# A change to a kernel

A Trainium2 kernel in raw Bass. Each change is traced through the code before it is run; then its result is given, and at the end why.

## The inputs

From the reference program:

~~~python
D_MODEL = 1024
BATCH = 1
SEQ = 256
DEPTH = 2
GRID_W = 64
CTX_LEN = 256
N_MIXERS = 3
CHUNK = 64
EPS = 1e-6
ALPHA = (2 * DEPTH) ** 0.25
BETA = (8 * DEPTH) ** -0.25
M_INNER = 2 * D_MODEL
M_HEADS = 4
M_DV = M_INNER // M_HEADS
M_DQK = M_DV // 2
M_CONV = 3
A_HEADS = 8
A_QLORA = 384
A_KVLORA = 256
A_DNOPE = 128
A_DROPE = 64
A_DV = 128
ROPE_BASE = 10000.0
Q_BLOCK = 128
G_HEADS = 4
G_DK = D_MODEL // (2 * G_HEADS)
G_DV = D_MODEL // G_HEADS
G_RANK = 16
G_TAU = 16.0
FFN_DIM = 2816
FFN_CONV = 3
D_MIX = D_MODEL
N_MIXERS_2 = 4
GROUP_W = D_MIX // N_MIXERS_2
N_PARTS = 10
D_IN = N_PARTS * GROUP_W
CONV_A_K = 31
DIFF_HEADS = 4
DIFF_DQK = GROUP_W // (2 * DIFF_HEADS)
DIFF_DV = 2 * DIFF_DQK
ROPE_HALF = DIFF_DQK // 2
CHUNK_2 = 128
SG_GROUPS = 4
SG_DIM = GROUP_W // SG_GROUPS
CONV_D_K = 3
D_FF = 4 * D_MODEL
_drawn_inputs = setup_inputs
def setup_inputs(seed=0):
    out = dict(first_inputs(seed))
    for name, value in second_inputs(seed + 1).items():
        if name != "x":
            out[name + "_2"] = value
    return out
def setup_inputs(seed=0):
    import zlib
    import numpy as np
    out = dict(_drawn_inputs(seed))
    spreads = {}
    factors = {'ada_b': 3.916,
     'ffn_conv_b': 8.0,
     'm_conv_b': 6.625,
     'm_norm_g': 8.0,
     'a_w_dq': 8.0,
     'a_q_norm': 8.0,
     'a_w_uq': 8.0,
     'a_w_dkv': 4.399,
     'a_kv_norm': 8.0,
     'a_w_ukv': 3.143,
     'a_w_out': 4.073,
     'conv_a_b_2': 8.0,
     'ln_a_g_2': 7.239,
     'ln_a_b_2': 64.0,
     'lam_q1_2': 3.938,
     'lam_k1_2': 5.672,
     'lam_q2_2': 8.0,
     'lam_k2_2': 8.0,
     'subln_g_2': 7.194,
     'sg_ln_g_2': 7.737,
     'sg_ln_b_2': 64.0,
     'sg_b_2': 7.562,
     'norm2_g_2': 3.477}
    for name, (base, spread) in spreads.items():
        noise = np.random.default_rng([zlib.crc32(name.encode()), seed]).standard_normal(out[name].shape)
        drawn = base * np.exp(spread * noise) if base else spread * noise
        out[name] = jnp.asarray(drawn.astype(out[name].dtype))
    for name, factor in factors.items():
        out[name] = (out[name] * factor).astype(out[name].dtype)
    return out
~~~

## The kernel

This version passes the check below. Parts that the changes do not touch are left out, as marked.

~~~python
import math
from contextlib import ExitStack
import numpy as np
import concourse.bass as bass
from concourse import mybir
F32 = mybir.dt.float32
F32R = mybir.dt.float32r
ALU = mybir.AluOpType
ACT = mybir.ActivationFunctionType
AX_X = mybir.AxisListType.X
P = 128
D = 1024
DT = D // P
CTX = 256
T = 512
LAT = slice(CTX, T)
# ... lines 17 to 19 left out
FFN_T = 22
MLA_H = 8
RING = 4
BANKS = 4
# ... lines 24 to 30 left out
DIFF_SCALE = 32 ** -0.5
# ... lines 32 to 36 left out
def halves(full):
    return [(slice(0, CTX), 1), (LAT, 0)] if full else [(LAT, 0)]
def rng(full):
    return slice(0, T) if full else LAT
# ... lines 41 to 49 left out
        self.order = order or range(row0, row0 + k_tiles)
        self.chunks = [list(range(k, min(k + self.kc, k_tiles))) for k in range(0, k_tiles, self.kc)]
        self.nch = len(self.chunks)
        self.tpg = 4 if token_major else self.width // P
        self.n_tiles = self.tpg * len(groups)
Z_TILES = ((2, 0), (2, 1), (0, 0), (1, 0), (0, 1), (1, 1), (6, 0), (6, 1), (7, 0), (7, 1), (8, 0), (8, 1), (9, 0), (9, 1),
           (5, 0), (5, 1))
Y_ORDER = (2, 6, 7, 4, 5, 0, 1, 3)
TURN_AT = ((3, 4, 5, 6, 7, 8, 9, 10, 11, 12, 13, 14), (4, 6, 7, 9, 10, 12, 13, 14))
SCORE_AT = tuple((2,) + at[:-1] for at in TURN_AT)
GROUP_SUM_AT = (11, 12)
# ... lines 61 to 70 stand in the diff
    out += [Linear("up", "m_w_up", 8, g256(8), freed_by="dve"),
            Linear("v", "m_w_v", 16, [span(i * 512, width=512) for i in range(4)], token_major=True, kc=2),
            Linear("qk", "m_w_qk", 16, g256(8)),
            Linear("og", "m_w_og", 8, [span(i * 512, width=512) for i in range(4)], token_major=True, kc=2),
            Linear("mout", "m_w_out", 16, g256(4), freed_by="dve")]
    def ffn(tag, layer, full):
        for half in range(2):
            fs = range(11 * half, 11 * half + 11)
            out.append(Linear(f"{tag}in{half}", ("ffn_w_in", layer), 8,
                              [np.concatenate([span(f * P), span(FFN_T * P + f * P)]) for f in fs],
# ... lines 81 to 131 left out
LIN, PHASES, UNITS, TILES, ADA_MACS = plan()
# ... lines 133 to 147 left out
    at, out = 0, {}
# ... lines 149 to 154 left out
VEC2_SPEC = [("ada_b_2", 96), ("norm1_g_2", 16), ("norm2_g_2", 16), ("conv_a_w_2", 124), ("conv_a_b_2", 4),
# ... lines 156 to 158 left out
V2, NV2 = columns(VEC2_SPEC)
def w_span(b):
    return (b * CTX, b * CTX + CTX) if b < 2 else (T + (b - 2) * T, T + (b - 1) * T)
def score_span(b):
    return (0, slice(b * CTX, (b + 1) * CTX)) if b < 2 else (b - 1, slice(0, T))
# ... lines 164 to 166 left out
def two_stacks(nc, A):
    with ExitStack() as ctx:
# ... lines 169 to 171 left out
        def sem(name):
            if name not in sems:
                sems[name] = ctx.enter_context(nc.semaphore(name))
            return sems[name]
# ... lines 176 to 193 left out
        X = xv[:, 0:8 * T].rearrange("p (t n) -> p t n", n=T)
        TMP = xv[:, 8 * T:16 * T].rearrange("p (t n) -> p t n", n=T)
        V = xv[:, :].rearrange("p (s e) -> p s e", e=4 * T)
        MEAN, RSTD = TMP[:, 6], TMP[:, 7]
# ... lines 198 to 210 left out
        MT = wgt[:, :].rearrange("p (t n) -> p t n", n=T)
# ... lines 212 to 235 left out
        with ExitStack() as st:
            vec2 = sb("vec2", [P, NV2], F32, st)
# ... lines 238 to 256 left out
            with ExitStack() as inner:
                z = sb("z", [P, 20, T], F32, inner)
                glu = sb("glu", [P, 2, 2, CTX + 30], F32, inner)
                conv = sb("conv", [P, 2, T], F32, inner)
# ... lines 261 to 272 left out
        def SQ(n):
            return TMP[:, 4 + n % 2]
        def scale_of(i, j):
            return TMP[:, 4 + i % 2, j * P:(j + 1) * P]
# ... lines 277 to 302 left out
        def _(pool):
# ... lines 304 to 309 left out
            last = LIN["qk"].u0 + 28
            for c in range(4):
                _, _, _, what, value = UNITS[last + c]
# ... lines 313 to 331 left out
            pool.wait_ge(sem("tile_done"), LIN["dkv"].t0)
            pool.dma_start(vec2[:], A["vec2"]).then_inc(sem("vec2_in"), 16)
            pool.dma_start(arope[:], A["arope"]).then_inc(sem("arope_in"), 16)
            pool.dma_start(arot[:], A["arot"]).then_inc(sem("arope_in"), 16)
            pool.wait_ge(sem("h_lo"), 8 * 3)
            pool.dma_start(X[:, :, 0:CTX], A["ctx2"]).then_inc(sem("ctx2_in"), 16)
            for l in range(2):
                pool.wait_ge(sem("tile_done"), LIN[f"kv{l}"].t0)
                for name, dst, src in (("drope", drope, A["drope"]), ("drot", drot, A["drot"]), ("sgw", sgw, A["sgw"][l])):
                    pool.dma_start(dst[:], src).then_inc(sem("mix_in"), 16)
# ... lines 342 to 347 stand in the diff
        def _(pe):
            nsq, ncall, nacc = [0], [0], [0]
            def first_modulation():
                pe.wait_ge(sem("crow_in0"), 16)
                for q in range(4):
                    mm = pe.matmul(PS[:, q, :], ones[0:1, :], cond_row[:, q * T:(q + 1) * T], start=True, stop=True)
                mm.then_inc(sem("crow_mm"), 1)
                for k in range(8):
                    pe.wait_ge(sem(f"ada0_in{k // 2}"), 16)
                    for half in range(2):
# ... lines 358 to 365 left out
            def linear(name, hi, lo, ready=(), each=None, behind=None, between=None):
# ... lines 367 to 370 left out
                for g in range(FRONT.get(name, 0), len(ph.groups)):
                    for c, ks in enumerate(ph.chunks):
# ... lines 373 to 375 left out
                        for m in range(ph.tpg):
# ... lines 377 to 380 left out
                            for kk, k in enumerate(ks):
                                if each and g == 0 and m == 0:
                                    pe.wait_ge(sem(each[0]), each[1] + k + 1)
                                if ph.token_major:
                                    at = slice(kk * ph.width, (kk + 1) * ph.width)
# ... lines 386 to 389 left out
                                else:
                                    at = slice(kk * ph.width + m * P, kk * ph.width + (m + 1) * P)
# ... lines 392 to 470 left out
            def gate_products():
                pe.wait_ge(sem("gate_wlo"), 1)
                for k in range(16):
                    w = slice(k * 16, (k + 1) * 16)
# ... lines 475 to 500 left out
            def gate_tile(h, b):
                ph, n = LIN["og"], 4 * h + b
                for c in range(4):
# ... lines 504 to 510 left out
                    for kk in range(2):
                        k, at = 2 * c + kk, slice(kk * T, (kk + 1) * T)
                        tok = slice(b * P, (b + 1) * P)
# ... lines 514 to 589 left out
            hl = (lambda k: h_hi[:, k, LAT], lambda k: h_lo[:, k, LAT])
            front(("dkv", "dkr"), *hx(True), ("h_lo", 16))
            sum_squares(2, 5, slice(0, T), ones[:], T)
            linear("dq", *hl)
            ckv_x = (lambda k: ckv_hi[:, k, :], lambda k: ckv_lo[:, k, :])
            sum_squares(3, 5, slice(0, CTX), ones[:], CTX)
# ... lines 596 to 601 left out
            for i in range(5):
                src = kr[:, LAT] if i == 4 else qr[:, i, :]
                pe.matmul(PS[:, 4 + i // 2, (i % 2) * CTX:(i % 2 + 1) * CTX], arot[:], src, start=True, stop=True)\
# ... lines 605 to 614 left out
            def mla_values(h):
# ... lines 616 to 618 left out
                for s in range(4):
                    mm = pe.matmul(PS[:, 2 + h % 2, 0:CTX], vm[:, s, h * P:(h + 1) * P],
                                   TMP[:, 2 + s // 2, (s % 2) * CTX:(s % 2 + 1) * CTX], start=(s == 0), stop=(s == 3))
                mm.then_inc(sem("att_o"), 1)
            mla_scores(0)
            for i in range(16):
# ... lines 625 to 629 left out
                for s in range(4):
                    mm = pe.transpose(PS[:, 4 + i % 2, s * P:(s + 1) * P], TMP[:, i % 2, s * P:(s + 1) * P], ident[:])
# ... lines 632 to 638 left out
            for l in range(2):
                full = l == 0
                if l == 0:
                    sum_squares(8, 5, slice(0, T), ones[:], T)
# ... lines 643 to 651 left out
                def z_tile(i):
                    g, m = divmod(i, 2)
                    pe.wait_ge(sem("free_act"), zp.free0 + i - 1)
                    for c in range(2):
                        u = zp.u0 + 2 * g + c
                        pe.wait_ge(sem("w_split"), u + 1)
                        for kk in range(4):
                            k, at = 4 * c + kk, slice(kk * zp.width + m * P, kk * zp.width + (m + 1) * P)
# ... lines 660 to 665 left out
                def sum_two(first, what):
                    for j in range(2):
                        pe.wait_ge(sem(what), 2 * l + j + 1)
                        mm = pe.matmul(PS[:, 4, r], ones[:], first(j), start=(j == 0), stop=(j == 1))
                    mm.then_inc(sem("xsum"), 1)
                def rotation_product(bank, part, i):
                    pe.matmul(PS[:, bank, part * CTX:(part + 1) * CTX], drot[:, 0, :], z[:, i, LAT], start=True, stop=True)\
# ... lines 673 to 729 left out
                def values(h):
# ... lines 731 to 733 left out
                    for c, nks in ([(slice(0, CTX), 2)] if full else []) + [(LAT, 4)]:
# ... lines 735 to 744 left out
                for i in range(16):
# ... lines 746 to 759 left out
                    if i == 10:
                        sum_squares(2, 5, r, ones[:], n)
                    if i == 11 and l == 0:
                        pe.wait_ge(sem("n2_xc"), 4 * l + 2)
                        group_sum(4)
                    if i == 12:
                        gate_turned()
                        if l == 1:
                            pe.wait_ge(sem("n2_xc"), 4 * l + 2)
                            group_sum(4)
                    if i == 13:
# ... lines 771 to 776 stand in the diff
                    if i in TURN_AT[l]:
                        at = TURN_AT[l].index(i)
                        turn(at)
                        if at and at % per_head == 0:
                            values(at // per_head - 1)
                values(3)
                sum_squares(2, 5, r, ones[:], n)
                pe.wait_ge(sem("ot"), 2 * l + 2)
                group_sum(6)
                item[0] += len(slots)
                y_hi, y_lo = (lambda p: z_hi(Y_ORDER[p])), (lambda p: z_lo(Y_ORDER[p]))
                def y_products(g, m, c):
# ... lines 789 to 794 left out
                    for kk in range(4):
                        p, at = 4 * c + kk, slice(kk * wo.width + m * P, kk * wo.width + (m + 1) * P)
# ... lines 797 to 812 left out
        def _(act):
# ... lines 814 to 850 left out
            for q in range(4):
                ins = act.activation(crow[:, q // 2, (q % 2) * T:(q % 2 + 1) * T], PS[:, q, :], ACT.Silu)
            ins.then_inc(sem("crow"), 1)
# ... lines 854 to 920 left out
            def decays(h):
                for i in range(8):
                    d, b = divmod(i, 4)
                    lo, hi = w_span(b)
                    first = P if (d, b) == (1, 1) else 0
# ... lines 926 to 930 left out
                    act.activation(WD[:, d, lo + first:hi], PS[:, 4 + d, first:hi - lo], ACT.Exp, bias=mneg[:, d, b, h:h + 1])\
# ... lines 932 to 984 left out
            def h_tiles(n_h, full, chunk, par):
                for t in range(8):
                    act.wait_ge(sem("h_made"), 8 * n_h + t + 1)
                    for i, (c, v) in enumerate(halves(full)):
                        ins = act.activation(h_hi[:, t, c], TMP[:, t % 4, c], ACT.Identity,
                                             bias=mod[:, par, 8 * chunk + t, v:v + 1])
                    ins.then_inc(sem("h_hi"), 1)
# ... lines 992 to 1001 left out
            def conv_ffn(tag, full, n):
                r = rng(full)
                for half in range(2):
                    ph = LIN[f"{tag}in{half}"]
                    split_to(ph.u0 + ph.nch + LEAD)
                    for f in range(11):
                        act.wait_ge(sem("free_dve"), ph.free0 + 2 * f + 1)
                        act.activation(TMP[:, 2 + f % 2, r], TMP[:, f % 2, r], ACT.Silu).then_inc(sem("sg"), 1)
                        split_to(ph.u0 + (f + 2) * ph.nch + LEAD)
                        act.wait_ge(sem("free_dve"), ph.free0 + 2 * f + 2)
                        act.activation(hid_hi[:, f, r], TMP[:, 4 + f % 2, r], ACT.Copy).then_inc(sem("hid_hi"), 1)
# ... lines 1013 to 1017 left out
            def mlp(tag, full):
                r = rng(full)
                for half in range(2):
                    ph = LIN[f"{tag}in{half}"]
                    base = hid0[tag] + 16 * half
                    def hi(i):
                        act.wait_ge(sem("prod"), base - 44 + i + 1)
                        act.activation(hid_hi[:, i, r], TMP[:, 4 + i % 2, r], ACT.Copy).then_inc(sem("hid_hi"), 1)
                    def relu(i, t):
# ... lines 1027 to 1029 left out
                        act.activation(TMP[:, i % 2, r], PS[:, t % BANKS, r], ACT.Relu).then_inc(sem("free_act"), 1)
# ... lines 1031 to 1041 left out
            for t in range(8):
                residual_bias(1, t, LAT, small[:, 32 + t:33 + t])
# ... lines 1044 to 1052 left out
            def c_hi(i):
                act.wait_ge(sem("c_made"), i + 1)
                dst, src = (ckv_hi[:, i, :], ckv[:, i, :]) if i < 2 else (cq_hi[:, i - 2, :], cq[:, i - 2, :])
                act.activation(dst, src, ACT.Copy).then_inc(sem("c_hi"), 1)
            phase("dkr", copy_to(lambda i: kr[:, :]))
            root(RSTD, 5, slice(0, T), CTX)
# ... lines 1059 to 1065 left out
            root(MEAN[:, 0:CTX], 5, slice(0, CTX), 3 * P)
# ... lines 1067 to 1071 left out
            def att_copy(i):
# ... lines 1073 to 1075 left out
                dst = TMP[:, 2:4, :].rearrange("p a (b q) -> p (a b) q", q=CTX)[:, :, (i % 2) * P:(i % 2 + 1) * P]
                act.activation(dst, PS[:, 4 + i % 2, :].rearrange("p (s q) -> p s q", s=4), ACT.Copy)\
                    .then_inc(sem("att_pt"), 1)
            def o_hi(h):
                act.wait_ge(sem("att_o"), h + 1)
                act.activation(h_hi[:, h, LAT], PS[:, 2 + h % 2, 0:CTX], ACT.Copy).then_inc(sem("o_hi"), 1)
            only_split("uqr")
            for i in range(16):
                act.wait_ge(sem("att_nb"), i + 1)
                c = 8 * (i % 2)
                act.activation(TMP[:, i % 2, :], PS[:, i % 2, :], ACT.Exp, bias=small[:, 8 + c:9 + c], scale=MLA_SCALE,
# ... lines 1087 to 1097 left out
            for t in range(8):
                residual_bias(3, t, LAT, vec1[:, V1["ln_b"] + 24 + t:V1["ln_b"] + 25 + t])
# ... lines 1100 to 1111 left out
            for l in range(2):
# ... lines 1113 to 1133 left out
                def exponentials(i):
# ... lines 1135 to 1137 left out
                    for x in range(len(blocks)):
                        for j in range(2):
                            e, cols = len(blocks) * j + x, slice(x * CTX, x * CTX + T // len(blocks))
                            ins = act.activation(probs[:, i % 2, j, cols], PS[:, 2 + j, cols], ACT.Exp, bias=small[:, c + 4 + e:c + 5 + e], scale=DIFF_SCALE,
                                                 accum_out=small[:, c + 8 + e:c + 9 + e])
                    ins.then_inc(sem("att_e"), 1)
                def first_scaled(i):
# ... lines 1145 to 1147 left out
                    for x in range(nb):
                        ap = probs[:, i % 2, 0, x * CTX:x * CTX + T // nb]
                        ins = act.activation(ap, ap, ACT.Identity, scale=small[:, c + 12 + x:c + 13 + x])
                    ins.then_inc(sem("att_sc"), 1)
# ... lines 1152 to 1158 left out
                def y_hi(p):
# ... lines 1160 to 1163 left out
                    act.activation(h_hi[:, Y_ORDER[p], r], TMP[:, p % 4, r], ACT.Copy).then_inc(sem("y_hi"), 1)
                for i in range(16):
# ... lines 1166 to 1188 left out
                    if i == 11:
                        for j in range(2):
                            act.wait_ge(sem("sv_n"), 2 * l + j + 1)
                            b = V2["sg_ln_b_2"] + 2 * l + j
                            act.activation(z[:, 12 + j, r], z[:, 12 + j, r], ACT.Identity, bias=vec2[:, b:b + 1])\
                                .then_inc(sem("sv_done"), 1)
                    if i == 12:
                        act.wait_ge(sem("st_t"), l + 1)
                        for k in (range(2) if full else range(1, 2)):
                            ins = act.activation(stok[:, 2 * k:2 * k + 2, :].rearrange("p s e -> p (s e)"),
                                                 PS[:, 4 + k, :], ACT.Copy)
                        ins.then_inc(sem("stok"), 1)
                    if i in TURN_AT[l]:
                        probs_copy(TURN_AT[l].index(i))
                    if i in SCORE_AT[l]:
                        at = SCORE_AT[l].index(i)
# ... lines 1205 to 1217 left out
                    if i == 14:
                        for j in range(2):
                            act.wait_ge(sem("n2_xc"), 4 * l + 2 + j + 1)
                            square(conv[:, j, r], n)
# ... lines 1222 to 1238 left out
                for j in range(2):
                    act.wait_ge(sem("conv_n"), 2 * l + j + 1)
                    g, b = V2["ln_a_g_2"] + 2 * l + j, V2["ln_a_b_2"] + 2 * l + j
                    act.wait_ge(sem("y_lo"), 8 * l + 2 + j)
                    act.activation(TMP[:, (5 + j) % 4, r], conv[:, j, r], ACT.Silu, bias=vec2[:, b:b + 1],
                                   scale=vec2[:, g:g + 1]).then_inc(sem("conv_y"), 1)
# ... lines 1245 to 1251 left out
            root(RSTD[:, LAT], 5, LAT, D, RMS_SUMS[8])
        @block.vector
        def _(dve):
# ... lines 1255 to 1280 left out
            def chained():
                chain[0] += 1
                return chain[0]
# ... lines 1284 to 1295 left out
            def mean(count, cols):
                nmean[0] += 1
                dve.wait_ge(sem("xsum"), nmean[0])
                dve.tensor_scalar(MEAN[:, cols], PS[:, 4, cols], 1.0 / count, None, ALU.mult).then_inc(sem("dve_chain"), 1)
                dve.wait_ge(sem("dve_chain"), chained())
            def modulation(layer, lo, hi, nv=2, gains=()):
                par = layer % 2
                vec, at = (vec1, V1["ada_b"]) if layer < 2 else (vec2, V2["ada_b_2"])
# ... lines 1304 to 1312 left out
                dve.tensor_tensor(mod[:, par, lo:hi, 0:nv], sums, bias, ALU.add).then_inc(sem("mod_read"), 1)
                nmod[0] += 1
                dve.wait_ge(sem("mod_read"), nmod[0])
                for chunk in (1, 4):
                    if lo <= 8 * chunk < hi:
                        scale = mod[:, par, 8 * chunk:8 * chunk + 8, 0:nv]
                        dve.tensor_scalar(scale, scale, 1.0, None, ALU.add).then_inc(sem("dve_chain"), 1)
                        dve.wait_ge(sem("dve_chain"), chained())
                        if gains:
                            g = gains[chunk // 3]
                            gain = vec2[:, g:g + 8].rearrange("p (m v) -> p m v", v=1).broadcast_to([P, 8, nv])
                            dve.tensor_tensor(scale, scale, gain, ALU.mult).then_inc(sem("dve_chain"), 1)
                            dve.wait_ge(sem("dve_chain"), chained())
            def affine(par, chunk, col, nv):
                scale, shift = (mod[:, par, 8 * c:8 * c + 8, 0:nv] for c in (chunk + 1, chunk))
                gain, bias = (vec1[:, V1[name] + col:V1[name] + col + 8] for name in ("ln_g", "ln_b"))
                wide = lambda v: v.rearrange("p (m v) -> p m v", v=1).broadcast_to([P, 8, nv])
                part = small[:, 24:24 + 8 * nv].rearrange("p (m v) -> p m v", v=nv)
                for out, a, b, op in ((part, scale, wide(bias), ALU.mult), (shift, shift, part, ALU.add),
                                      (scale, scale, wide(gain), ALU.mult)):
                    dve.tensor_tensor(out, a, b, op).then_inc(sem("dve_chain"), 1)
                    dve.wait_ge(sem("dve_chain"), chained())
                for at, v in ((24, gain), (32, bias)):
                    dve.tensor_scalar(small[:, at:at + 8], v, ALPHA, None, ALU.mult).then_inc(sem("dve_chain"), 1)
                    dve.wait_ge(sem("dve_chain"), chained())
# ... lines 1338 to 1358 left out
            for t in range(8):
                if t % 4 == 0:
                    dve.wait_ge(sem(f"x0_in{t // 4}"), 16)
                for c, v in halves(True):
                    ins = dve.tensor_scalar(MT[:, t, c], MT[:, t, c], scalar(0, 1, t, v), scalar(0, 0, t, v), ALU.mult, ALU.add)
                ins.then_inc(sem("h_made"), 1)
# ... lines 1365 to 1372 left out
            def conv3(dst, src, taps, bias=None, last=None):
                d, s = segments(dst), segments(src)
                if bias is not None:
                    dve.tensor_scalar(dst, src, taps[1], bias, ALU.mult, ALU.add).then_inc(sem("dve_chain"), 1)
                    dve.wait_ge(sem("dve_chain"), chained())
                else:
                    dve.tensor_scalar(dst, src, taps[1], None, ALU.mult).then_inc(sem("dve_chain"), 1)
                    dve.wait_ge(sem("dve_chain"), chained())
                dve.scalar_tensor_tensor(out=d[:, :, 1:], in0=s[:, :, 0:CTX - 1], scalar=taps[0], in1=d[:, :, 1:],
                                         op0=ALU.mult, op1=ALU.add).then_inc(sem("dve_chain"), 1)
                dve.wait_ge(sem("dve_chain"), chained())
                ins = dve.scalar_tensor_tensor(out=d[:, :, 0:CTX - 1], in0=s[:, :, 1:], scalar=taps[2],
                                               in1=d[:, :, 0:CTX - 1], op0=ALU.mult, op1=ALU.add)
                if last:
                    ins.then_inc(sem(last), 1)
                else:
                    ins.then_inc(sem("dve_chain"), 1)
                    dve.wait_ge(sem("dve_chain"), chained())
            def col(vec, at):
                return vec[:, at:at + 1]
            def up(i, t):
# ... lines 1394 to 1401 left out
                taps = [col(vec1, V1["m_conv_w"] + 16 * k + i) for k in range(3)]
                conv3(MT[:, i % 4, :], PS[:, b, :], taps, col(vec1, V1["m_conv_b"] + i), last="free_dve")
# ... lines 1404 to 1417 left out
            def forget_gates():
                for q in range(4):
                    dve.wait_ge(sem("gate_rows"), q + 1)
                    dve.tensor_scalar(gates[:, q, :], PS[0:4, 4 + q, :], small[0:4, q:q + 1], None, ALU.add)\
                        .then_inc(sem("gate_pre"), 1)
                dve.wait_ge(sem("gate_pre"), 4)
                dve.tensor_scalar(gates[:, 4:6, :], gates[:, 2:4, :], -1.0, None, ALU.mult).then_inc(sem("dve_chain"), 1)
                dve.wait_ge(sem("dve_chain"), chained())
                dve.tensor_tensor(gates[:, 4:6, :], gates[:, 4:6, :], gates[:, 2:4, :], ALU.min).then_inc(sem("gate_neg"), 1)
            def gate_sums():
                dve.wait_ge(sem("gate_ln"), 1)
                dve.tensor_scalar(gates[:, 2:4, :], gates[:, 2:4, :], 0.0, None, ALU.min).then_inc(sem("dve_chain"), 1)
                dve.wait_ge(sem("dve_chain"), chained())
                dve.tensor_tensor(gates[:, 2:4, :], gates[:, 2:4, :], gates[:, 4:6, :], ALU.subtract)\
                    .then_inc(sem("dve_chain"), 1)
                dve.wait_ge(sem("dve_chain"), chained())
                def scan(dst, src, op, backward):
                    d, s = gates[:, dst, :], gates[:, src, :]
                    if not backward:
                        dve.tensor_tensor_scan(d, s, s, 0.0, op, ALU.bypass).then_inc(sem("dve_chain"), 1)
                        dve.wait_ge(sem("dve_chain"), chained())
                        return
                    dve.tensor_tensor_scan(d[:, 0:CTX][:, ::-1], s[:, 0:CTX][:, ::-1], s[:, 0:CTX][:, ::-1], 0.0, op, ALU.bypass)\
                        .then_inc(sem("dve_chain"), 1)
                    dve.wait_ge(sem("dve_chain"), chained())
                    dve.tensor_tensor_scan(d[:, LAT][:, ::-1], s[:, LAT][:, ::-1], s[:, LAT][:, ::-1], d[:, 0:1], op, ALU.bypass)\
                        .then_inc(sem("dve_chain"), 1)
                    dve.wait_ge(sem("dve_chain"), chained())
                scan(4, 2, ALU.add, False)
                scan(5, 3, ALU.add, True)
# ... lines 1448 to 1451 left out
                dve.tensor_tensor(gates[:, 4:6, :], gates[:, 4:6, :], gates[:, 2:4, :], ALU.add).then_inc(sem("gate_m"), 1)
# ... lines 1453 to 1470 left out
            def head_weights(h):
                for i in range(8):
                    d, b = divmod(i, 4)
                    lo, hi = w_span(b)
                    first = P if (d, b) == (1, 1) else 0
# ... lines 1476 to 1478 left out
                    dve.scalar_tensor_tensor(out=WD[:, d, lo + first:hi], in0=WD[:, d, lo + first:hi], scalar=1.0,
                                             in1=PS[:, bank, cols][:, first:], op0=ALU.min, op1=ALU.mult,
# ... lines 1481 to 1484 left out
                    .then_inc(sem("dve_chain"), 1)
                dve.wait_ge(sem("dve_chain"), chained())
                dve.tensor_tensor(den, den, floor[:, :, :, h], ALU.max).then_inc(sem("dve_chain"), 1)
                dve.wait_ge(sem("dve_chain"), chained())
                dve.reciprocal(inv, den).then_inc(sem("inv"), 1)
                dve.wait_ge(sem("inv"), h + 1)
                for b in range(4):
                    lo, hi = w_span(b)
                    first = P if b == 1 else 0
                    dve.wait_ge(sem("wscale"), 4 * h + b + 1)
                    dve.scalar_tensor_tensor(out=WD[:, 0, lo + first:hi], in0=WD[:, 1, lo + first:hi], scalar=inv[:, 1, b:b + 1],
                                             in1=WD[:, 0, lo + first:hi], op0=ALU.mult, op1=ALU.add).then_inc(sem("wsum"), 1)
            def head_gated(h):
# ... lines 1498 to 1502 left out
                dve.tensor_scalar(hrs, hsq, 1.0 / T, EPS, ALU.mult, ALU.add).then_inc(sem("hvar"), 1)
# ... lines 1504 to 1517 left out
            dve.tensor_scalar(X[:, :, :], X[:, :, :], ALPHA, None, ALU.mult).then_inc(sem("dve_chain"), 1)
            dve.wait_ge(sem("dve_chain"), chained())
            nacc = [0]
            def residual(name, full, par, chunk, adds=None):
                r = rng(full)
                sq0 = nsq_after[nvar[0]] - 8
                def add_tile(i):
# ... lines 1525 to 1527 left out
                    first = X[:, 0, r] if i == 1 else MEAN[:, r]
                    dve.tensor_tensor(MEAN[:, r], first, X[:, i, r], ALU.add).then_inc(sem("tiles_added"), 1)
                    nacc[0] += 1
                def add_square(i):
# ... lines 1532 to 1535 left out
                    first = SQ(sq0)[:, 0:n] if i == 1 else RSTD[:, r]
                    dve.tensor_tensor(RSTD[:, r], first, SQ(sq0 + i)[:, 0:n], ALU.add)\
                        .then_inc(sem("sq_used"), 2 if i == 1 else 1)
                def evacuate(i, t):
# ... lines 1540 to 1542 left out
                    for c, v in halves(full):
                        ins = dve.scalar_tensor_tensor(out=X[:, i, c], in0=PS[:, t % BANKS, c], scalar=scalar(par, chunk, i, v),
                                                       in1=X[:, i, c], op0=ALU.mult, op1=ALU.add)
                    ins.then_inc(sem("free_dve"), 1)
# ... lines 1547 to 1555 left out
            def h_tiles(n_h, full, par, chunk):
                def lo(t):
                    dve.wait_ge(sem("h_hi"), 8 * n_h + t + 1)
                    for c, v in halves(full):
                        ins = dve.scalar_tensor_tensor(out=h_lo[:, t, c], in0=TMP[:, t % 4, c], scalar=scalar(par, chunk, t, v),
                                                       in1=h_hi[:, t, c].bitcast(F32), op0=ALU.add, op1=ALU.subtract)
                    ins.then_inc(sem("h_lo"), 1)
                for t in range(8):
                    if t >= 4:
                        dve.wait_ge(sem("h_lo"), 8 * n_h + t - 3)
                    for c, v in halves(full):
                        ins = dve.scalar_tensor_tensor(out=TMP[:, t % 4, c], in0=X[:, t, c], scalar=scalar(par, chunk + 1, t, v),
                                                       in1=RSTD[:, c], op0=ALU.mult, op1=ALU.mult)
                    ins.then_inc(sem("h_made"), 1)
# ... lines 1570 to 1583 left out
            def conv_ffn(tag, layer, full):
                r = rng(full)
                for half in range(2):
                    ph = LIN[f"{tag}in{half}"]
                    base = hid0[tag] + 11 * half
                    def lo(f):
                        dve.wait_ge(sem("hid_hi"), base + f + 1)
                        dve.tensor_tensor(hid_lo[:, f, r], TMP[:, 4 + f % 2, r], hid_hi[:, f, r].bitcast(F32), ALU.subtract)\
                            .then_inc(sem("hid_lo"), 1)
                    split_to(ph.u0 + ph.nch + LEAD)
                    for f in range(11):
                        tile = 11 * half + f
                        t = ph.t0 + 2 * f
                        taps = [col(vec1, V1["ffn_conv_w"] + (3 * layer + k) * FFN_T + tile) for k in range(3)]
# ... lines 1598 to 1601 left out
                        conv3(TMP[:, f % 2, r], PS[:, t % BANKS, r], taps, bias, last="free_dve")
# ... lines 1603 to 1611 left out
                        dve.tensor_tensor(TMP[:, 4 + f % 2, r], TMP[:, 2 + f % 2, r], PS[:, (t + 1) % BANKS, r], ALU.mult)\
# ... lines 1613 to 1627 left out
            for t in range(8):
                residual_scale(t, LAT, small[:, 24 + t:25 + t])
# ... lines 1630 to 1632 left out
            def c_lo(i):
                dve.wait_ge(sem("c_hi"), i + 1)
                dst, src, hi = (ckv_lo, ckv, ckv_hi) if i < 2 else (cq_lo, cq, cq_hi)
                j = i if i < 2 else i - 2
                dve.tensor_tensor(dst[:, j, :], src[:, j, :], hi[:, j, :].bitcast(F32), ALU.subtract).then_inc(sem("c_lo"), 1)
# ... lines 1638 to 1652 left out
            def rotate(i, n, n0, ap, table, bank):
                dve.wait_ge(sem("rot"), n0 + min(i // 2 * 2 + 2, n))
                tmp = TMP[:, i, 0:CTX]
                dve.tensor_tensor(tmp, PS[:, bank + i // 2, (i % 2) * CTX:(i % 2 + 1) * CTX], table[:, 1, :], ALU.mult)
                dve.tensor_tensor(ap, ap, table[:, 0, :], ALU.mult).then_inc(sem("dve_chain"), 1)
                dve.wait_ge(sem("dve_chain"), chained())
                dve.tensor_tensor(ap, ap, tmp, ALU.add).then_inc(sem("roped"), 1)
            for i in range(5):
                rotate(i, 5, 0, kr[:, LAT] if i == 4 else qr[:, i, :], arope, 4)
            dve.wait_ge(sem("roped"), 5)
            def mla_probs(i):
                c = 8 * (i % 2)
                dve.wait_ge(sem("att_e"), i + 1)
                dve.reciprocal(small[:, 11 + c:12 + c], small[:, 9 + c:10 + c]).then_inc(sem("dve_chain"), 1)
                dve.wait_ge(sem("dve_chain"), chained())
                dve.tensor_scalar(TMP[:, i % 2, :], TMP[:, i % 2, :], small[:, 11 + c:12 + c], None, ALU.mult)\
                    .then_inc(sem("att_p"), 1)
            def o_lo(h):
                dve.wait_ge(sem("o_hi"), h + 1)
                dve.tensor_tensor(h_lo[:, h, LAT], PS[:, 2 + h % 2, 0:CTX], h_hi[:, h, LAT].bitcast(F32), ALU.subtract)\
                    .then_inc(sem("o_lo"), 1)
            for i in range(16):
                c = 8 * (i % 2)
                dve.wait_ge(sem("att_s"), i + 1)
                dve.tensor_reduce(small[:, 10 + c:11 + c], PS[:, i % 2, :], AX_X, ALU.max).then_inc(sem("dve_chain"), 1)
                dve.wait_ge(sem("dve_chain"), chained())
# ... lines 1679 to 1691 left out
            modulation(2, 0, 48, gains=(V2["norm1_g_2"], V2["norm2_g_2"]))
            centred(False)
            for t in range(8):
                residual_scale(t, LAT, col(vec1, V1["ln_g"] + 24 + t))
# ... lines 1696 to 1699 left out
            def mlp(tag, full, par):
                r = rng(full)
                for half in range(2):
                    name = f"{tag}in{half}"
                    base = hid0[tag] + 16 * half
                    def lo(i):
                        dve.wait_ge(sem("hid_hi"), base + i + 1)
                        dve.tensor_tensor(hid_lo[:, i, r], TMP[:, 4 + i % 2, r], hid_hi[:, i, r].bitcast(F32), ALU.subtract)\
                            .then_inc(sem("hid_lo"), 1)
                    def square_relu(i, t):
                        dve.wait_ge(sem("free_act"), LIN[name].free0 + i + 1)
                        dve.wait_ge(sem("hid_lo"), base + i - 1)
                        dve.tensor_tensor(TMP[:, 4 + i % 2, r], TMP[:, i % 2, r], TMP[:, i % 2, r], ALU.mult)\
# ... lines 1713 to 1719 left out
            for l in range(2):
# ... lines 1721 to 1723 left out
                if l:
                    gains = (V2["norm1_g_2"] + 8, V2["norm2_g_2"] + 8)
                    modulation(3, 0, 16, gains=gains)
                    modulation(3, 16, 48, 1, gains)
                rms(4 + 2 * l, True, l, 0)
                only_split(f"kv{l}")
                zp, wo = LIN[f"z{l}"], LIN[f"wo{l}"]
                seqs = slice(0, 2) if full else slice(1, 2)
                slots = att_slots(full)
                base, rot0, att0 = item[0], 5 + 4 * l, 8 + 4 * l
                lam_init = 0.8 - 0.6 * math.exp(-0.3 * l)
                taps, done, last = conv_taps(), [0], [0, 0]
# ... lines 1736 to 1743 stand in the diff
                        dst, src = segments(conv[:, j, r]), glu[:, j, seqs, k:k + CTX]
                        w = col(vec2, V2["conv_a_w_2"] + (31 * l + k) * 2 + j)
# ... lines 1746 to 1756 stand in the diff
                    dve.tensor_tensor(tmp, PS[:, bank, part * CTX:(part + 1) * CTX], drope[:, 1, :], ALU.mult)
                    dve.tensor_tensor(ap, ap, drope[:, 0, :], ALU.mult).then_inc(sem("dve_chain"), 1)
                    dve.wait_ge(sem("dve_chain"), chained())
                    dve.tensor_tensor(ap, ap, tmp, ALU.add).then_inc(sem("roped"), 1)
                def lambdas():
                    dve.wait_ge(sem("lam_exp"), l + 1)
                    dve.tensor_tensor(small[:, 52:53], small[:, 51:52], small[:, 50:51], ALU.subtract).then_inc(sem("dve_chain"), 1)
                    dve.wait_ge(sem("dve_chain"), chained())
                    dve.tensor_scalar(small[:, 53:54], small[:, 52:53], -lam_init, None, ALU.add).then_inc(sem("lam"), 1)
                    dve.tensor_scalar(small[:, 54:55], col(vec2, V2["subln_g_2"] + l), 1.0 - lam_init, None, ALU.mult)\
                        .then_inc(sem("dve_chain"), 1)
                    dve.wait_ge(sem("dve_chain"), chained())
                    dve.wait_ge(sem("lam"), l + 1)
                def maxima(i):
# ... lines 1771 to 1773 left out
                        .then_inc(sem("dve_chain"), 1)
                    dve.wait_ge(sem("dve_chain"), chained())
                    dve.tensor_scalar(small[:, c + 4:c + 4 + 2 * nb], small[:, c:c + 2 * nb], -DIFF_SCALE, None, ALU.mult)\
                        .then_inc(sem("att_nb"), 1)
                def factors(i):
                    c, nb = 8 + 16 * (i % 2), len(slots[i][1])
                    dve.wait_ge(sem("att_e"), base + i + 1)
                    dve.reciprocal(small[:, c + 12:c + 12 + 2 * nb], small[:, c + 8:c + 8 + 2 * nb]).then_inc(sem("dve_chain"), 1)
                    dve.wait_ge(sem("dve_chain"), chained())
                    second = small[:, c + 12 + nb:c + 12 + 2 * nb]
                    dve.tensor_scalar(second, second, small[:, 53:54], None, ALU.mult).then_inc(sem("att_r"), 1)
                def differences(i):
# ... lines 1786 to 1788 left out
                    for x in range(nb):
                        p0, p1 = (probs[:, i % 2, j, x * CTX:x * CTX + T // nb] for j in range(2))
                        ins = dve.scalar_tensor_tensor(out=p0, in0=p1, scalar=small[:, c + 12 + nb + x:c + 13 + nb + x], in1=p0,
                                                       op0=ALU.mult, op1=ALU.add)
                    ins.then_inc(sem("att_p"), 1)
# ... lines 1794 to 1796 left out
                def y_slot(p):
                    if 8 * l + p - 3 > 0:
                        dve.wait_ge(sem("y_lo"), 8 * l + p - 3)
                    return TMP[:, p % 4, r]
                def y_lo(p):
                    dve.wait_ge(sem("y_hi"), 8 * l + p + 1)
                    j = Y_ORDER[p]
                    dve.tensor_tensor(h_lo[:, j, r], TMP[:, p % 4, r], h_hi[:, j, r].bitcast(F32), ALU.subtract)\
# ... lines 1805 to 1808 left out
                def short_conv(j):
                    out = y_slot(1 + j)
                    dve.tensor_tensor(z[:, 16 + j, r], z[:, 16 + j, r], z[:, 18 + j, r], ALU.mult).then_inc(sem("dve_chain"), 1)
                    dve.wait_ge(sem("dve_chain"), chained())
                    conv3(out, z[:, 16 + j, r], [col(vec2, V2["conv_d_w_2"] + (3 * l + k) * 2 + j) for k in range(3)])
# ... lines 1814 to 1819 left out
                dve.memset(glu[:].rearrange("p j s n -> p (j s n)"), 0.0).then_inc(sem("dve_chain"), 1)
                dve.wait_ge(sem("dve_chain"), chained())
                for i in range(16):
# ... lines 1823 to 1827 left out
                        lambdas()
                    if i == 1:
                        turned(4, 6, 1, 3)
                    if i == 2:
                        turned(5, 4, 0, 4)
                    if i == 11:
                        rstd()
                        for j in range(2):
                            gain = col(vec2, V2["sg_ln_g_2"] + 2 * l + j)
                            dve.scalar_tensor_tensor(out=z[:, 12 + j, r], in0=z[:, 12 + j, r], scalar=gain, in1=RSTD[:, r],
                                                     op0=ALU.mult, op1=ALU.mult).then_inc(sem("sv_n"), 1)
# ... lines 1839 to 1845 stand in the diff
                    if i in (3, 5):
                        gated_linear_unit((i - 3) // 2)
                    if i == 8:
                        mean(CTX, r)
                        for j in range(2):
                            dve.tensor_tensor(z[:, 12 + j, r], z[:, 12 + j, r], MEAN[:, r], ALU.subtract).then_inc(sem("n2_xc"), 1)
                    if i == 10:
                        out_tile(0)
                    if i == 13:
                        rstd()
                        y_diff(0)
                        for j in range(2):
                            dve.wait_ge(sem("sg_mm"), 2 * l + j + 1)
                            bias = sgb[:, j, :].rearrange("p (c q) -> p c q", c=1).broadcast_to([P, n // P, P])
                            dve.tensor_tensor(z[:, 12 + j, r].rearrange("p (c q) -> p c q", q=P),
# ... lines 1861 to 1867 stand in the diff
                            dve.tensor_tensor(conv[:, j, r], conv[:, j, r], MEAN[:, r], ALU.subtract).then_inc(sem("n2_xc"), 1)
                        short_conv(0)
                    if i == 15:
                        short_conv(1)
                y_lo(0)
                y_lo(1)
                dve.wait_ge(sem("sg_used"), 2 * (l + 1))
                y_gate(0)
                out_tile(1)
                y_gate(1)
                for p in (2, 3):
# ... lines 1879 to 1883 left out
                for j in range(2):
                    dve.tensor_tensor(conv[:, j, r], conv[:, j, r], RSTD[:, r], ALU.mult).then_inc(sem("conv_n"), 1)
# ... lines 1886 to 1895 left out
            for t in range(8):
                dve.scalar_tensor_tensor(out=X[:, t, LAT], in0=X[:, t, LAT], scalar=col(vec2, V2["final_g_2"] + t),
                                         in1=RSTD[:, LAT], op0=ALU.mult, op1=ALU.mult).then_inc(sem("final"), 1)
# ... lines 1899 to 1908 left out
        at = (pos // 64 if j < 2 * n else pos % 64).astype(np.float32)
# ... lines 1910 to 1919 left out
def kernel(**inputs):
# ... lines 1921 to 1925 left out
    for u, (ph, g, c, _, _) in enumerate(UNITS):
        src = a[ph.source[0]][ph.source[1]] if isinstance(ph.source, tuple) else a[ph.source][0]
        ks = ph.chunks[c]
        rows = np.concatenate([np.arange(ph.order[k] * P, (ph.order[k] + 1) * P) for k in ks])
        part = src[rows][:, ph.groups[g]].reshape(len(ks), P, -1).transpose(1, 0, 2)
# ... lines 1931 to 1941 left out
    arrays = {
# ... lines 1943 to 1951 left out
        "vec2": columns_of(vecs, VEC2_SPEC),
# ... lines 1953 to 1977 left out
~~~

## The check

Each version is built for the chip and then run in the instruction-level simulator with its race detector on. The run must end, and the outputs must be finite and agree with the reference within bounds. A version can fail by a data race, a semaphore race, a deadlock, NaN or inf, wrong values, a read of memory that it has not written, or a refusal by the build. The simulator fills memory that was never written with NaN and refuses most reads of bytes that still belong to an earlier tile. The race detector takes semaphore waits and drains, with what follows from them, as order. Queue order serves between TensorE's matmuls and transposes, except in the row-tile case below; on another engine it does not order a compute instruction's write after an earlier compute instruction's read, whatever the distance. It also counts as data races, when nothing orders them, two engines on one PSUM bank and 32-partition quadrant, reads included; two matmuls from different row tiles of one tiling mode into one bank and quadrant; and two Pool instructions in which different Q7 cores both read or both write the same 16 partitions, the cores being counted from each operand's start partition. A wait on an engine's compute instruction covers its earlier compute instructions. Most reads of SBUF or PSUM bytes last written under another tensor's name are refused, padding included.

## Change 1, to the kernel above

~~~diff
--- before.py
+++ after.py
@@ -61,10 +61,9 @@
 LN_EXP = "natural_log_exp_and_others"
 def att_slots(full):
     return [(h, blocks) for h in range(4) for blocks in ([(0, 1)] if full else []) + [(2,), (3,)]]
+DVE_TAPS = 11
 def conv_taps():
-    first = [(k, 0) for k in range(12)]
-    both = [(k, j) for i in range(19) for k, j in ((i, 1), (12 + i, 0))]
-    return first + both + [(k, 1) for k in range(19, 31)]
+    return [(k, 0) for k in range(DVE_TAPS)] + [(k, 1) for k in range(31)]
 def plan():
     g256 = lambda n, at=0: [span(at + i * 256, width=256) for i in range(n)]
     out = []
@@ -342,6 +341,19 @@
                 for g in range(4):
                     pool.dma_start(sgb[64 * (g % 2):64 * (g % 2) + 64, g // 2, :],
                                    A["sgb"][l, g:g + 1, :].broadcast_to([64, P])).then_inc(sem("mix_in"), 16)
+                seqs, r = (slice(0, 2), slice(0, T)) if l == 0 else (slice(1, 2), LAT)
+                wide = lambda i: TMP[:, i, r].rearrange("p (s n) -> p s n", n=CTX)
+                pool.wait_ge(sem("glu_made"), 2 * l + 1)
+                for k in range(DVE_TAPS, 31):
+                    at = V2["conv_a_w_2"] + (31 * l + k) * 2
+                    src, first = glu[:, 0, seqs, k:k + CTX], k == DVE_TAPS
+                    if k > DVE_TAPS + 1:
+                        pool.wait_ge(sem("pool_sum"), (30 - DVE_TAPS) * l + k - DVE_TAPS - 1)
+                    pool.tensor_scalar(wide(2 if first else 3), src, vec2[:, at:at + 1], None, ALU.mult).then_inc(sem("pool_tap"), 1)
+                    pool.wait_ge(sem("pool_tap"), (31 - DVE_TAPS) * l + k - DVE_TAPS + 1)
+                    if not first:
+                        ins = pool.tensor_tensor(wide(2), wide(2), wide(3), ALU.add)
+                        ins.then_inc(sem("pool_sum" if k < 30 else "pool_taps"), 1)
             pool.wait_ge(sem("final"), 8)
             pool.dma_start(A["out"], X[:, :, LAT]).then_inc(sem("out_done"), 16)
         @block.tensor
@@ -771,6 +783,7 @@
                         gate_mixed()
                     if i == 14:
                         pe.wait_ge(sem("sg_used"), 2 * (l + 1))
+                        pe.wait_ge(sem("conv_in"), 2 * (l + 1))
                         sum_two(lambda j: conv[:, j, r], "conv_in")
                     if i in SCORE_AT[l]:
                         scores(SCORE_AT[l].index(i))
@@ -1736,8 +1749,8 @@
                 def gated_linear_unit(j):
                     dve.wait_ge(sem("sig"), 2 * l + j + 1)
                     dve.tensor_tensor(glu[:, j, seqs, 15:15 + CTX], segments(z[:, j, r]), segments(z[:, 2 + j, r]), ALU.mult)\
-                        .then_inc(sem("dve_chain"), 1)
-                    dve.wait_ge(sem("dve_chain"), chained())
+                        .then_inc(sem("glu_made"), 1)
+                    dve.wait_ge(sem("glu_made"), 2 * l + j + 1)
                 def convolve(count):
                     for _ in range(min(count, len(taps))):
                         k, j = taps.pop(0)
@@ -1746,11 +1759,15 @@
                         if k == 0:
                             ins = dve.tensor_scalar(dst, src, w, col(vec2, V2["conv_a_b_2"] + 2 * l + j), ALU.mult, ALU.add)
                         else:
-                            dve.wait_ge(sem("tap"), 60 * l + last[j])
+                            dve.wait_ge(sem("tap"), (30 + DVE_TAPS) * l + last[j])
                             ins = dve.scalar_tensor_tensor(out=dst, in0=src, scalar=w, in1=dst, op0=ALU.mult, op1=ALU.add)
                         done[0] += k < 30
                         last[j] = done[0]
                         ins.then_inc(sem("tap" if k < 30 else "conv_in"), 1)
+                def both_parts():
+                    dve.wait_ge(sem("tap"), (30 + DVE_TAPS) * l + last[0])
+                    dve.wait_ge(sem("pool_taps"), l + 1)
+                    dve.tensor_tensor(conv[:, 0, r], conv[:, 0, r], TMP[:, 2, r], ALU.add).then_inc(sem("conv_in"), 1)
                 def turned(i, bank, part, n_rot):
                     ap, tmp = z[:, i, LAT], TMP[:, i - 4, 0:CTX]
                     dve.wait_ge(sem("rot"), rot0 + n_rot)
@@ -1839,7 +1856,7 @@
                     if i in SCORE_AT[l]:
                         at = SCORE_AT[l].index(i)
                         maxima(at)
-                        convolve(4 if i >= 4 else 0)
+                        convolve(3 if i >= 4 else 0)
                         factors(at)
                         convolve(1 if i >= 4 else 0)
                         differences(at)
@@ -1861,7 +1878,9 @@
                                               PS[:, 4 + j, r].rearrange("p (c q) -> p c q", q=P), bias, ALU.add)\
                                 .then_inc(sem("sg_used"), 1)
                     if i >= 4:
-                        convolve((1 if i in SCORE_AT[l] else 6) if i < 13 else len(taps))
+                        convolve((0 if i in SCORE_AT[l] else 5) if i < 13 else len(taps))
+                    if i == 13:
+                        both_parts()
                     if i == 14:
                         mean(CTX, r)
                         for j in range(2):
~~~

### Trace

1. Hunks in order.
   - `conv_taps`: the DVE list becomes 11 taps for j=0 (k 0..10), then 31 for j=1.
   - Pool block: inside `for l in range(2)`, taps k 11..30 of j=0. It reads `glu[:, 0]` and `vec2`, writes `TMP[:, 2]` and `TMP[:, 3]`, and uses semaphores `glu_made`, `pool_tap`, `pool_sum` and `pool_taps`.
   - PE at i=14: an extra wait on `conv_in`.
   - `gated_linear_unit`: increments and waits on `glu_made` instead of `dve_chain`.
   - `convolve`: per-layer multiplier 60 becomes 41. New `both_parts` adds `TMP[:, 2]` into `conv[:, 0]` and increments `conv_in`.
   - DVE loop: counts 4/1/6 become 3/0/5, and `both_parts()` is called at i=13.

2. DVE tap list and `tap`. The line `done[0] += k < 30` counts 11 for j=0 and 30 for j=1, which is 41 per layer and equals `30 + DVE_TAPS`. Layer 0: k=1, j=0 waits for 1; k=10 waits for 10. The first j=1 tap has k=0 and no wait, and it makes `done` 12. Its k=1 waits for 12, and k=30 waits for 41. Layer 1 adds 41 to each of these. The multiplier fits.

3. Can a j=1 tap run before `gated_linear_unit(1)` at i=5? In layer 0, `SCORE_AT[0]` is 2..13. i=4 issues 3+1+0 = 4 taps and i=5 another 4, so 8 are out when i=5 ends, fewer than 11. In layer 1, `SCORE_AT[1]` is (2,4,6,7,9,10,12,13). i=4 issues 4, and i=5 issues 5 after the unit has been made, total 9. No j=1 tap comes early. By i=13 the lists hold 42-36 = 6 and 42-39 = 3 taps. `convolve(len(taps))` empties whatever is left before `both_parts()`.

4. `conv_in`. The k=30, j=1 tap increments it first and `both_parts` second, both on DVE. A wait for 2l+1 alone would let PE read `conv[:, 0]` too early. The new `pe.wait_ge(sem("conv_in"), 2 * (l + 1))` precedes `sum_two`, so both parts are finished. `both_parts` itself waits for `tap` 41l+11, the last DVE write of `conv[:, 0]`, and for `pool_taps` l+1.

5. `glu_made`. It is incremented once per call, to 1 and 2 in layer 0 and to 3 and 4 in layer 1. The DVE wait `2 * l + j + 1` matches. The removed increment and removed `chained()` go together, so `dve_chain` stays consistent. Pool waits for 2l+1, which is the j=0 product over the zeroed `glu`. The other DVE write then goes to `glu[:, 1]`, which Pool does not read.

6. Operands on Pool. Everything is fp32 in SBUF with start partition 0, so each core keeps to its own partitions. Layer 0 shapes are [128,2,256] against `wide` of [128,2,256]; layer 1 gives [128,1,256] on both sides. The scalar is a [P,1] column of `vec2`. Pool issued the DMA for `vec2` without a printed wait of its own. DVE reads `vec2` in `modulation(2, ...)` before `glu_made`, so the order would come through DVE; the DVE wait on `vec2_in` is in left-out lines.

7. Are `TMP[:, 2]` and `TMP[:, 3]` free? `turned(5, 4, 0, 4)` uses `TMP[:, 1]` at i=2, and `rms` and any `turned` of tiles 6 and 7 stand before i=3 on DVE, so the `glu_made` wait covers them. Squares use slots 4 and 5, and the mean and rstd use 6 and 7. `short_conv(0)` at i=14 uses slot 1. `short_conv(1)` writes slot 2 at i=15, after `both_parts` has read it. That read is followed by `conv_in`, PE, `xsum` and the DVE wait in `mean`, which orders the write. Slot 3 is next a `y_slot(3)`, behind the `pool_taps` wait. The destination of `probs_copy` is left out. The printed slot uses show no overlap.

8. Pool's own chain, layer 0. k=11: scaled product into slot 2, `pool_tap` 1, wait for 1, no add. k=12: the condition `k > DVE_TAPS + 1` is false, product into slot 3, `pool_tap` 2, wait for 2, add, `pool_sum` 1. k=13: wait for `pool_sum` 0+13-11-1 = 1, met; then it becomes 2. Middle, k=20: wait for 8; the adds of k 12..19 are 8, met. k=29: wait for 17, met; its add makes 18. k=30: wait for 18, met. Its add increments `pool_taps`, because `"pool_sum" if k < 30 else "pool_taps"`. Layer 0 therefore completes, each write of slot 3 behind the add that read it.

9. Does the same hold in layer 1? `pool_tap` receives 20 increments per layer (k 11..30), and the multiplier `31 - DVE_TAPS` is 20: consistent. `pool_sum` receives increments only for k 12..29, which is 18 per layer. Its wait has multiplier `30 - DVE_TAPS` = 19. Layer 1 begins with `pool_sum` at 18. k=11: no wait on it, `pool_tap` 21. k=12: still no wait, `pool_tap` 22, the add raises `pool_sum` to 19. k=13: wait for 19+13-11-1 = 20. The value is 19.

10. Can anything else raise `pool_sum`? The name is new in this hunk, and its only increment is the add that stands after this very wait on the same in-order Pool program. Pool stays at k=13 of layer 1. `pool_taps` stays at 1, so DVE stops in `both_parts` of layer 1, where `dve.wait_ge(sem("pool_taps"), l + 1)` needs 2. PE then waits for `conv_in` 4, `final` never reaches 8, and the output DMA is never issued.

11. Could Pool cause an earlier cycle? In layer 0 it waits for the product at i=3, after issuing that layer's `mix_in` DMAs. DVE needs Pool again only at i=13. Layer 1's DMAs come after layer 0's taps, which end without needing anything later. No earlier cycle appears.

12. Weighing. The stuck `pool_sum` wait (20 against 19) follows from plain counts and holds on every schedule. Layer 0's accesses are ordered in the printed lines; a clash of slots 2 and 3 with a left-out user is only a possibility. The forecast is that the run hangs in the second layer.

Verdict before the run: it deadlocks (chance of passing: 2 in 100).

### Result

The version deadlocked.

~~~text
DeadlockException: Deadlock detected!
simulate(): machine quiescent with 29 timeline(s) still parked — deadlock:
  core 0 I-1192: parked on SemWait { wait: SyncWait { sync_type: semaphore, id: 118, ant_name: Some("w_split"), wait_mode: sem_ge_imm, wait_value: Some(385), wait_reg: None }, receive_overhead_ns: 0 }
  core 0 I-12768: parked on SemWait { wait: SyncWait { sync_type: semaphore, id: 202, ant_name: Some("conv_in"), wait_mode: sem_ge_imm, wait_value: Some(4), wait_reg: None }, receive_overhead_ns: 12 }
  core 0 I-1519: parked on SemWait { wait: SyncWait { sync_type: semaphore, id: 142, ant_name: Some("pool_sum"), wait_mode: sem_ge_imm, wait_value: Some(20), wait_reg: None }, receive_overhead_ns: 35 }
[cut]
~~~

## Trying a fix

Step 9 found this fault. The message's `pool_sum` wait_value 20 (I-1519) is its k=13 wait in layer 1, one above the reachable 19; the `conv_in` wait for 4 (I-12768) is downstream. The multiplier must equal the 18 increments per layer, hence `29 - DVE_TAPS`.

~~~diff
--- before.py
+++ after.py
@@ -349,5 +349,5 @@
                     src, first = glu[:, 0, seqs, k:k + CTX], k == DVE_TAPS
                     if k > DVE_TAPS + 1:
-                        pool.wait_ge(sem("pool_sum"), (30 - DVE_TAPS) * l + k - DVE_TAPS - 1)
+                        pool.wait_ge(sem("pool_sum"), (29 - DVE_TAPS) * l + k - DVE_TAPS - 1)
                     pool.tensor_scalar(wide(2 if first else 3), src, vec2[:, at:at + 1], None, ALU.mult).then_inc(sem("pool_tap"), 1)
                     pool.wait_ge(sem("pool_tap"), (31 - DVE_TAPS) * l + k - DVE_TAPS + 1)
~~~

Layer 1 now waits for 19 at k=13, which the k=12 add supplies, and for 36 at k=30, which the k=29 add supplies. Layer 0 is unchanged, and the `pool_tap` and `tap` multipliers already match their 20 and 41 increments. What remains is a clash of `TMP[:, 2]` or `TMP[:, 3]` with a left-out user such as `probs_copy`, now exposed in layer 1 too. The printed uses show none, so a pass is likely. Chance of passing: 83 in 100.

The patched version passed the check.

The passing run confirms that with `29 - DVE_TAPS` both layers' Pool taps end and every wait behind them is met; the patched version was not run on a chip. The patch cures the fault: each `pool_sum` wait asks for exactly the `pool_sum` increments that stand before it. It gives up no overlap and no part of the change, and no other printed multiplier needs mending. The forecast's doubt about `probs_copy` rested on left-out lines.

## Why change 1 failed

The deciding rule comes from the code: a wait for at least a count stays parked for good when the count is above every increment that can come before it, and here the next increment stands behind the wait in Pool's own program. Before the change DVE did all the taps, and its `tap` multiplier of 60 equalled its increments per layer. By the same count a chip would hang too (not run).

The trace in hindsight. Step 9 decided it, with step 10 showing that nothing else raises `pool_sum`; both hold. Steps 6 and 7 rested partly on left-out lines: the DVE wait on `vec2_in`, tiles 6 and 7 of `turned`, and the destination of `probs_copy`. The patched version keeps the same slots 2 and 3 and the same `vec2` read and passed, so in the simulator those doubts are settled. The trace did not check the `glu` memset of layer 1 against Pool's layer 0 reads; the `pool_taps` wait in `both_parts` orders it.

To carry over. When a loop inside a layer loop signals a semaphore on only some of its trips, count the increments per layer from the condition on `then_inc` and compare them with the layer multiplier in each wait. Run the second layer's first waits by hand, since layer 0 hides a wrong multiplier.
